# A change to a kernel

A Trainium2 kernel in raw Bass. Each change is traced through the code before it is run; then its result is given, and at the end why.

## The inputs

From the reference program:

~~~python
D_MODEL = 1024
BATCH = 1
SEQ = 256
DEPTH = 2
HEAD_DIM = 64
EPS = 1e-6
A_HEADS = 8
A_PATTERNS = ((128, 1), (512, 4), (2048, 16))
B_Q_HEADS = 8
B_KV_HEADS = 2
B_GROUP = B_Q_HEADS // B_KV_HEADS
B_WINDOW = 128
ATTN_BLOCK = 128
ROPE_THETA = 500000.0
ROT_DIM = HEAD_DIM // 4
C_HEADS = 8
C_KEY_DIM = D_MODEL // C_HEADS
C_VAL_DIM = D_MODEL // C_HEADS
C_CHUNK = 64
D_FF = (7 * D_MODEL) // 2
N_EXPERTS = 8
TOP_K = 2
MOE_BLOCK = 128
N_EVEN = (DEPTH + 1) // 2
N_ODD = DEPTH // 2
A_WIDTH = A_HEADS * HEAD_DIM
B_Q_WIDTH = B_Q_HEADS * HEAD_DIM
B_KV_WIDTH = B_KV_HEADS * HEAD_DIM
IN_ATTN = 3 * A_WIDTH + B_Q_WIDTH + 2 * B_KV_WIDTH
MIX_ATTN = A_WIDTH + B_Q_WIDTH
C_K_WIDTH = C_HEADS * C_KEY_DIM
C_V_WIDTH = C_HEADS * C_VAL_DIM
IN_REC = 2 * C_K_WIDTH + 2 * C_V_WIDTH
kernel_name = "hybrid_dilated_swa_hgrn2_moe"
~~~

The reference program's inputs, by name, type and shape:

~~~text
x: float32 [1, 256, 1024]
positions: int32 [1, 256]
g_mix: float32 [2, 1024]
g_ffn: float32 [2, 1024]
g_final: float32 [1024]
w_in_attn: float32 [1, 1024, 2304]
w_out_attn: float32 [1, 1024, 1024]
attn_sinks: float32 [1, 8]
w_in_rec: float32 [1, 1024, 4096]
rec_lower_bounds: float32 [2, 1024]
rec_norm_g: float32 [1, 1024]
w_out_rec: float32 [1, 1024, 1024]
w_gate_dense: float32 [1, 1024, 3584]
w_up_dense: float32 [1, 1024, 3584]
w_down_dense: float32 [1, 3584, 1024]
w_router: float32 [1, 1024, 8]
w_gate_moe: float32 [1, 8, 1024, 3584]
w_up_moe: float32 [1, 8, 1024, 3584]
w_down_moe: float32 [1, 8, 3584, 1024]
~~~

## The kernel

This version passes the check below. Parts that the changes do not touch are left out, as marked.

~~~python
from contextlib import ExitStack
import numpy as np
import concourse.bass as bass
from concourse import mybir
ALU = mybir.AluOpType
ACT = mybir.ActivationFunctionType
AX = mybir.AxisListType
F32 = mybir.dt.float32
F32R = mybir.dt.float32r
I32 = mybir.dt.int32
U32 = mybir.dt.uint32
U8 = mybir.dt.uint8
P = 128
TT = 2
TOK = P * TT
D = 1024
KC = D // P
# ... lines 18 to 24 left out
FF = 3584
NE = 8
CAP = 128
HALF = CAP // 2
UNIT = 2048
BLK = 512
RAW = 7
SPL = 3
FB = FF // BLK
FCH = FF // P
FFN_UNITS = 4 * FB + FCH // 2
# ... lines 36 to 40 left out
GATE, UP, TR, YB = 0, 2, 4, 6
# ... lines 42 to 51 left out
LAST = ((TR, TR + 1), (GATE, UP))
SMALL_FROM = 5
BEFORE_LOOP = ((0, False), (5, True), (1, False))
LOOP_PLACE = 2
BEHIND_LOOP = ((6, True), (3, False), (7, True), (4, False))
LAST_PLACE = 4
FIRST_BLOCK = (0, 4, 5, 2, 15, 1, 3, 14)
OVER_BLOCK = 6
LAST_BLOCK = FIRST_BLOCK[LAST_PLACE]
# ... lines 61 to 66 stand in the diff
    return 6 * g if g > 1 else 5 * g
OUT_R = ((0, 1), (6, 7))
class Tally:
    def __init__(self):
        self.count, self.per, self.var, self.rounds = {}, {}, None, 0
    def at(self, key, less=0):
        c = self.count.get(key, 0) - less
        p = self.per.get(key, 0)
# ... lines 75 to 78 left out
    def enter(self, var, per):
        self.var, self.per, self.start = var, per, dict(self.count)
    def leave(self, rounds):
        for k in set(self.count) | set(self.per):
            got = self.count.get(k, 0) - self.start.get(k, 0)
            assert got == self.per.get(k, 0), (k, got, self.per.get(k, 0))
# ... lines 85 to 93 left out
def build(nc, x, positions, g_mix, g_ffn, g_final, w_in_attn, w_out_attn, attn_sinks, w_in_rec,
          rec_lower_bounds, rec_norm_g, w_out_rec, w_gate_dense, w_up_dense, w_down_dense,
          w_router, w_gate_moe, w_up_moe, w_down_moe, out):
    ctx = ExitStack()
    with ctx:
# ... lines 99 to 102 left out
        raw = sb("raw", [P, RAW, UNIT])
        w_hi = sb("w_hi", [P, SPL, UNIT], F32R)
        w_lo = sb("w_lo", [P, SPL, UNIT], F32R)
        X = sb("X", [P, TT, D])
        U = sb("U", [P, TT, D])
        t_hi = sb("t_hi", [P, KC, TOK], F32R)
        t_lo = sb("t_lo", [P, KC, TOK], F32R)
# ... lines 110 to 112 left out
        ident = sb("ident", [P, P])
# ... lines 114 to 128 left out
        wr = sb("wr", [P, KC, NE])
# ... lines 130 to 151 left out
        bank = [ctx.enter_context(nc.psum_tensor(f"bank{i}", [P, BLK], F32)) for i in range(8)]
# ... lines 153 to 174 left out
        H = w_at(0, TT * FF).rearrange("p (t f) -> p t f", t=TT)
# ... lines 176 to 215 left out
        unit_done = sem("unit_done")
        full = [sem(f"full{i}") for i in range(8)]
        free = [sem(f"free{i}") for i in range(8)]
# ... lines 219 to 264 left out
        for b in range(FB):
# ... lines 266 to 276 left out
        U0 = len(stream)
        assert FFN_UNITS % RAW == 0 and FFN_UNITS % SPL == 0
        FILLS = {GATE: 4, GATE + 1: 3 + 1, UP: 4, UP + 1: 3 + 1, TR: 4, TR + 1: 3, YB: 1, YB + 1: 1}
        FULLS = {GATE + 1: 1, UP + 1: 1, TR: 4, TR + 1: 3}
        ROUND = dict([(f"fill{b}", c) for b, c in FILLS.items()] + [(f"full{b}", c) for b, c in FULLS.items()],
                     unit=FFN_UNITS)
# ... lines 283 to 288 left out
        def _(sp):
# ... lines 290 to 293 left out
            def load(src, k):
                seen = n.step("unit")
                if k >= RAW:
                    sp.wait_ge(lo_done, n.at("unit", RAW))
# ... lines 298 to 304 left out
                    sp.dma_start(dst[:, 0:2, :], src[:, 0:2, :]).then_inc(head_in, 16)
                    sp.dma_start(dst[:, 2:4, :], src[:, 2:4, :]).then_inc(loaded[0], 16)
                    return
                sp.dma_start(dst, src).then_inc(loaded[k % RAW], 16)
            for k, src in enumerate(stream):
# ... lines 310 to 321 stand in the diff
            def load_phase(e_down, e_next):
                at = U0 + GU
                for pair in range(2 * FB):
                    load_pair(e_next, pair, at)
                    at += 2
                    if pair >= LAG:
                        load(expert_unit(GU + pair - LAG, e_down), at)
                        at += 1
                for j in range(2 * FB - LAG, DOWN):
                    load(expert_unit(GU + j, e_down), at)
                    at += 1
            for pair in range(2 * FB):
                load_pair(0, pair, U0 + 2 * pair)
# ... lines 335 to 341 left out
            with sp.Fori(0, before) as i:
                n.enter(i, {"unit": FFN_UNITS})
                load_phase(sp.value_load(turn_of[0:1, bass.ds(i, 1)], min_val=0, max_val=NE - 1),
                           sp.value_load(turn_of[0:1, bass.ds(i + 1, 1)], min_val=0, max_val=NE - 1))
                n.leave(before)
            e_down = sp.value_load(turn_of[0:1, bass.ds(before, 1)], min_val=0, max_val=NE - 1)
# ... lines 348 to 351 left out
            for j in range(DOWN):
                load(expert_unit(GU + j, e_down), U0 + GU + j)
            ov = out[0].rearrange("(t p) d -> p t d", p=P)
            for t in range(TT):
                for m, ready in ((1, out_done), (0, out_left)):
                    ms = slice(m * BLK, (m + 1) * BLK)
# ... lines 358 to 361 left out
        def _(pool):
            pool.memset(ident[:], 0.0).then_inc(pool_seq, 1)
# ... lines 364 to 368 left out
            pool.affine_select(out=ident[:], in_=ident[:], compare_op=ALU.not_equal, fill=1.0, base=0,
# ... lines 370 to 385 left out
            for q in range(NE):
                pool.memset(tab[:, 0, q:q + 1], float(FIRST_BLOCK[q] * CAP - 1)).then_inc(tab_set, 1)
# ... lines 388 to 392 left out
            pool.memset(tab[:, 2, 0:SMALL_FROM], float(CAP)).then_inc(tab_set, 1)
            pool.memset(tab[:, 2, SMALL_FROM:NE], float(HALF)).then_inc(tab_set, 1)
# ... lines 395 to 405 left out
            pool.wait_ge(unit_done, 20)
            pool.memset(zeros, 0.0).then_inc(zero_set, 1)
            pool.wait_ge(zero_set, 1)
            for r in range(1, 2 * NE):
                pool.dma_start(sent[r * CAP:(r + 1) * CAP, :], zeros).then_inc(zeroed, 16)
            for r in (*range(OVER_BLOCK, OVER_BLOCK + NE), LAST_BLOCK):
                pool.dma_start(done[r * CAP:(r + 1) * CAP, :], zeros).then_inc(zeroed, 16)
            for q in range(SMALL_FROM, NE):
                r = FIRST_BLOCK[q] * CAP + HALF
                pool.dma_start(done[r:r + HALF, :], zeros[0:HALF]).then_inc(zeroed, 16)
            pool.wait_ge(zeroed, 16 * ZEROED)
            pool.dma_start(sent[2 * NE * CAP:, :], zeros).then_inc(y_stored, 16)
# ... lines 418 to 426 left out
            for j in range(4):
                pool.wait_ge(qp_done, j + 1)
                pair = [w[:, j * BLK:(j + 1) * BLK].rearrange("p (n two) -> p n two", two=2) for w in (qT, kT)]
# ... lines 430 to 503 left out
            pool.tensor_copy(gl[:].rearrange("p (t o) -> p t o", o=1),
                             gates[:, :, bass.ds(e_last, 1)]).then_inc(last_done, 1)
# ... lines 506 to 508 left out
            def fetch(lower, upper):
                pool.wait_ge(rows_sent, 16 * 2 * TT)
                pool.dma_start(xrow[0:HALF], sent_h[:, bass.ds(lower, 1), :]).then_inc(row_block, 16)
                pool.dma_start(xrow[HALF:CAP], sent_h[:, bass.ds(upper, 1), :]).then_inc(row_block, 16)
# ... lines 513 to 515 left out
            def store_small(half_block, halves_before):
                pool.dma_start(done_h[:, bass.ds(half_block, 1), :], ybuf[0:HALF]).then_inc(half_stored, 16)
# ... lines 518 to 525 left out
            pool.wait_ge(unit_done, U0 + GU - 1)
# ... lines 527 to 530 left out
            pool.wait_ge(unit_done, rounds_past)
# ... lines 532 to 538 left out
            with pool.Fori(0, before) as i:
                pool.wait_ge(unit_done, i * FFN_UNITS + (rounds_past + FFN_UNITS))
# ... lines 541 to 544 left out
                pool.dma_start(done_v[:, bass.ds(i + FIRST_BLOCK[LOOP_PLACE - 1], 1), :], ybuf).then_inc(y_stored, 16)
            for q in range(4):
                past = rounds_past + FFN_UNITS * (1 + q)
                if q < 3:
                    pool.wait_ge(unit_done, before * FFN_UNITS + past)
                    fetch(ahead_of[q + 1][0] + 1, ahead_of[q + 1][1] + 1)
                results_ready(before + (2 + q))
                if q == 0:
                    pool.dma_start(done_v[:, bass.ds(before + FIRST_BLOCK[LOOP_PLACE - 1], 1), :], ybuf).then_inc(y_stored, 16)
                elif q == 2:
                    pool.dma_start(done_v[:, bass.ds(ahead_of_third + 1, 1), :], ybuf).then_inc(y_stored, 16)
# ... lines 556 to 573 left out
        def _(act):
# ... lines 575 to 578 left out
            def wait_full(b):
                n.step(f"fill{b}")
                act.wait_ge(full[b], n.step(f"full{b}"))
            def wait_units(k, *banks):
                saw_product(*banks)
                act.wait_ge(unit_done, unit_at(k))
# ... lines 585 to 587 left out
            def saw_product(*banks):
                for b in banks:
                    n.step(f"fill{b}")
            def drained(*banks):
                for b in banks:
                    act.wait_ge(free[b], n.at(f"fill{b}"))
# ... lines 594 to 597 left out
            def split_to(k):
                while n.count.get("half", 0) < 2 * k:
                    at = n.count["half"] = n.count.get("half", 0) + 1
                    u, r = (at + 1) // 2, ((at + 1) // 2 - 1) % RAW
                    if at % 2:
                        n.step("unit")
                        n.step(f"loaded{r}", 16)
                        if u > 1:
                            act.wait_ge(loaded[r], n.at(f"loaded{r}"))
                        else:
                            act.wait_ge(head_in, 16)
                        if u > SPL:
                            act.wait_ge(unit_done, n.at("unit", SPL))
                        half = slice(0, UNIT // 2)
                        act.activation(w_hi[:, (u - 1) % SPL, half], raw[:, r, half], ACT.Copy).then_inc(hi_half, 1)
                    else:
                        if u == 1:
                            act.wait_ge(loaded[0], 16)
                        half = slice(UNIT // 2, UNIT)
                        act.activation(w_hi[:, (u - 1) % SPL, half], raw[:, r, half], ACT.Copy).then_inc(hi_done, 1)
# ... lines 618 to 656 left out
            def place(nb, b):
                to, src = proj_place(nb, 0, bank[b])
                act.activation(to, src, ACT.Copy, scale=ss[:, 0, 4:5]).then_inc(free[b], 1)
# ... lines 660 to 680 left out
            for s in range(AH + BH + 3):
                if s == 6:
                    wait_units(9, 3)
                    for t in range(TT):
                        to, src = proj_place(4, t, bank[3][:, t * 256:(t + 1) * 256])
# ... lines 686 to 735 left out
            def ffn_dense(base):
                for b in range(FB):
                    split_to(base + 4 * b + 5)
                    wait_units(base + 4 * b + 2, GATE, GATE + 1)
                    for t in range(TT):
                        act.activation(H[:, t, b * BLK:(b + 1) * BLK], bank[GATE + t][:], ACT.Silu,
                                       scale=ss[:, 1, 4 + t:5 + t]).then_inc(free[GATE + t], 1)
# ... lines 743 to 751 left out
            def hidden_hi(g):
                wait_full(TR + g % 2)
                act.activation(h_hi[:, g % 2, :], bank[TR + g % 2][:], ACT.Copy).then_inc(hh_done, 1)
            def hidden_beside(g):
                wait_full(TR + g % 2)
# ... lines 757 to 765 left out
            for j in range(4):
                saw_product(j)
                drained(j)
                if j == 0:
                    saw_product(6)
# ... lines 771 to 774 left out
            for j in range(4):
                saw_product(4 + j)
                drained(4 + j)
                act.activation(qT[:, j * BLK:(j + 1) * BLK], qT[:, j * BLK:(j + 1) * BLK],
                               ACT.Silu).then_inc(sg_done, 1)
                split_to(min(61 + j, 63) + SPL)
            def evict(nb):
                saw_product(2 * nb % 4, 2 * nb % 4 + 1)
                act.wait_ge(unit_done, 63 + 2 * nb + 2)
                cs = slice(nb % 2 * BLK, (nb % 2 + 1) * BLK)
                for t in range(TT):
                    act.activation((V if nb < 2 else U)[:, t, cs], bank[2 * nb % 4 + t][:],
                                   ACT.Copy if nb < 2 else ACT.Silu,
# ... lines 788 to 798 left out
            for i in range(LEVELS + 1):
                saw_product(level_bank(i, 0), level_bank(i, 1))
# ... lines 801 to 811 left out
            next_stage(3, 24, U0, OUT_R[0] + OUT_R[1])
            saw(0, 1)
            split_to(U0 + AHEAD)
# ... lines 815 to 818 left out
            def gather_hi(rows_t):
                for m, b in enumerate((GATE + 1, UP + 1)):
                    wait_full(b)
                    for c in range(4):
                        k = 4 * m + c
                        act.activation(rows_t[:, k, 0:CAP], bank[b][:, c * P:(c + 1) * P], ACT.Copy,
                                       scale=col[:, 24 + k:25 + k]).then_inc(th_done, 1)
# ... lines 826 to 837 stand in the diff
                act.wait_ge(unit_done, unit_at(to - SPL))
                if small:
                    hidden_beside(g)
                    split_to(to + 2)
                    hidden_hi_small(g)
                else:
                    hidden_hi(g)
            def left_results():
                act.wait_ge(y_stored, n.step("stored", 16))
                wait_units(start + FFN_UNITS, YB, YB + 1)
# ... lines 848 to 862 stand in the diff
                    hidden_hi(1)
                else:
                    split_to(start + behind_pair(2 * FB - 1) + SPL)
                    act.wait_ge(unit_done, unit_at(start + behind_pair(2 * FB - 1)))
                    gather_hi(t_hi)
# ... lines 868 to 875 stand in the diff
                phase(small)
                n.rounds += 1
            act.wait_ge(rounds_in, 1)
            before = act.value_load(nrounds[0:1, 0:1], min_val=1, max_val=NE + 1)
            with act.Fori(0, before) as i:
# ... lines 881 to 885 left out
            for _, small in BEHIND_LOOP[:-1]:
                phase(small, small and n.rounds == 5)
                n.rounds += 1
            hidden_hi(0)
            for g in range(2, 7):
                split_to(start + 2 * (g - 2) + 2 + SPL)
                act.wait_ge(unit_done, unit_at(start + 2 * (g - 2) + 2))
# ... lines 893 to 897 left out
            act.wait_ge(unit_done, unit_at(start + DOWN))
            act.activation(y_hi[1], bank[YB + 1][:].rearrange("p (c n) -> p c n", c=4), ACT.Copy).then_inc(yh_done, 1)
            saw_product(YB, YB + 1)
            def part_square(t, m):
                saw(LAST[t][m])
                drained(LAST[t][m])
                ms = slice(m * BLK, (m + 1) * BLK)
# ... lines 905 to 920 left out
        def _(dve):
# ... lines 922 to 925 left out
            def wait_full(b):
                n.step(f"fill{b}")
                dve.wait_ge(full[b], n.step(f"full{b}"))
            def wait_units(k, *banks):
                saw_product(*banks)
                dve.wait_ge(unit_done, unit_at(k))
# ... lines 932 to 934 left out
            def saw_product(*banks):
                for b in banks:
                    n.step(f"fill{b}")
            def drained(*banks):
                for b in banks:
                    dve.wait_ge(free[b], n.at(f"fill{b}"))
# ... lines 941 to 944 left out
            def split_to(k):
                while n.count.get("half", 0) < 2 * k:
                    at = n.count["half"] = n.count.get("half", 0) + 1
                    u = (at + 1) // 2
                    s, r = (u - 1) % SPL, (u - 1) % RAW
                    if at % 2:
                        dve.wait_ge(hi_half, n.step("unit"))
                        half = slice(0, UNIT // 2)
                        dve.tensor_tensor(w_lo[:, s, half], raw[:, r, half], w_hi[:, s, half].bitcast(F32),
                                          ALU.subtract).then_inc(lo_half, 1)
                    else:
                        dve.wait_ge(hi_done, n.at("unit"))
                        half = slice(UNIT // 2, UNIT)
                        dve.tensor_tensor(w_lo[:, s, half], raw[:, r, half], w_hi[:, s, half].bitcast(F32),
                                          ALU.subtract).then_inc(lo_done, 1)
# ... lines 960 to 985 left out
            dve.wait_ge(full[6], 1)
# ... lines 987 to 989 left out
            dve.wait_ge(full[7], 1)
# ... lines 991 to 1047 left out
            def place(nb, b):
                to, src = proj_place(nb, 1, bank[b])
                dve.tensor_scalar(to, src, ss[:, 0, 5:6], None, ALU.mult).then_inc(free[b], 1)
# ... lines 1051 to 1086 left out
            for s in range(AH + BH + 3):
# ... lines 1088 to 1093 left out
                if s < AH + BH:
                    k, g = s % 3, s >= AH
                    if s >= 3:
                        dve.wait_ge(full[PB], n.at(f"full{PB}"))
# ... lines 1098 to 1146 left out
            def add_halves(nb, banks):
                for c in range(2):
                    for t in range(TT):
                        cs = slice(c * 256, (c + 1) * 256)
                        xb = X[:, t, nb * BLK + c * 256:nb * BLK + (c + 1) * 256]
                        dve.tensor_tensor(xb, xb, bank[banks[t]][:, cs], ALU.add).then_inc(
# ... lines 1153 to 1156 left out
            def hidden_lo(g):
                wait_full(TR + g % 2)
                dve.wait_ge(hh_done, n.step("hh"))
                dve.tensor_tensor(h_lo[:, g % 2, :], bank[TR + g % 2][:], h_hi[:, g % 2, :].bitcast(F32),
                                  ALU.subtract).then_inc(free[TR + g % 2], 1)
            def hidden_sum(g):
                wait_full(TR + g % 2)
# ... lines 1164 to 1166 left out
            def hidden_lo_small(g):
                dve.wait_ge(hh_done, n.step("hh"))
                dve.tensor_tensor(h_pack[:, g % 2, :, 1, :], summed[:, g % 2], h_pack[:, g % 2, :, 0, :].bitcast(F32),
                                  ALU.subtract).then_inc(free[TR + g % 2], 1)
# ... lines 1171 to 1183 left out
            def h_block(b, t, up_bank, gate_bank, rs=None):
                drained(gate_bank)
                hb = H[:, t, b * BLK:(b + 1) * BLK]
                if rs is None:
                    dve.tensor_tensor(hb, hb, bank[up_bank][:], ALU.mult).then_inc(free[up_bank], 1)
                else:
                    dve.scalar_tensor_tensor(hb, bank[up_bank][:], rs, hb, ALU.mult, ALU.mult).then_inc(free[up_bank], 1)
            base = 13
            for b in range(FB):
# ... lines 1193 to 1203 left out
                wait_units(base + 4 * b + 4, UP, UP + 1)
# ... lines 1205 to 1213 left out
            wait_units(base + FFN_UNITS, YB + 1, GATE + 1)
# ... lines 1215 to 1318 left out
            def o_scaled(hf):
                drained(2 * hf, 2 * hf + 1)
                for t in range(TT):
                    f4 = 2 * t + hf
                    for c in range(4):
                        hd = 4 * hf + c
                        uv = U[:, t, hd * P:(hd + 1) * P]
# ... lines 1326 to 1401 left out
            def gather_lo(rows_t):
                for m, b in enumerate((GATE + 1, UP + 1)):
                    wait_full(b)
                    dve.wait_ge(th_done, n.step("th", 4))
                    for c in range(4):
                        k = 4 * m + c
                        ins = dve.scalar_tensor_tensor(
                            rows_t[:, k, CAP:2 * CAP], bank[b][:, c * P:(c + 1) * P], col[:, 24 + k:25 + k],
                            rows_t[:, k, 0:CAP].bitcast(F32), ALU.mult, ALU.subtract)
                    ins.then_inc(free[b], 1)
# ... lines 1412 to 1422 stand in the diff
                if small:
                    hidden_sum(g)
                    split_to(to + 2)
                    hidden_lo_small(g)
                else:
                    hidden_lo(g)
            def right_results():
                dve.wait_ge(y_stored, n.step("stored", 16))
                wait_units(start + FFN_UNITS, YB, YB + 1)
# ... lines 1432 to 1441 stand in the diff
                    hidden_lo(1)
                else:
# ... lines 1444 to 1454 stand in the diff
            dve.wait_ge(rounds_in, 1)
            before = dve.value_load(nrounds[0:1, 0:1], min_val=1, max_val=NE + 1)
            with dve.Fori(0, before) as i:
                n.enter(i, dict(ROUND, th=8, hh=7, stored=16))
                phase(False)
# ... lines 1460 to 1462 left out
            for _, small in BEHIND_LOOP[:-1]:
                phase(small, small and n.rounds == 5)
# ... lines 1465 to 1477 left out
            saw_product(YB, YB + 1)
# ... lines 1479 to 1502 left out
        def _(pe):
            n = Tally()
            def open_bank(b):
                last = n.at(f"fill{b}")
                n.step(f"fill{b}")
                if not (isinstance(last, int) and last == 0):
                    pe.wait_ge(free[b], last)
            def drained(*banks):
                for b in banks:
                    pe.wait_ge(free[b], n.at(f"fill{b}"))
            def unit():
                s = n.count.get("u", 0) % SPL
                n.count["u"] = n.count.get("u", 0) + 1
                pe.wait_ge(lo_half, n.step("unit"))
                return s
            def unit_rest():
                pe.wait_ge(lo_done, n.at("unit"))
            def triple(o, lh, ll, rh, rl, start, stop):
                pe.matmul(o, lh, rh, start=start, stop=False)
                pe.matmul(o, lh, rl, start=False, stop=False)
                return pe.matmul(o, ll, rh, start=False, stop=stop)
            def pair(o, packed, rh, rl, start, stop):
                pe.matmul(o, packed, rh, start=start, stop=False)
                return pe.matmul(o, packed, rl, start=False, stop=stop)
            def transposes(rows_of, halves=((), ()), parts=range(4), early=0):
                for j in parts:
# ... lines 1529 to 1538 left out
                    last.then_inc(full[TB[j]], 1)
            def cols_block(banks, tiles, n_cols=BLK, units=2, fresh=()):
                for b in banks:
                    open_bank(b)
                for h in range(units):
                    if fresh:
                        drained(*fresh[h * len(fresh) // 2:(h + 1) * len(fresh) // 2])
                    col_unit(banks, tiles, h, units, n_cols)
            def col_unit(banks, tiles, h, units, n_cols=BLK):
# ... lines 1548 to 1550 left out
                last.then_inc(unit_done, 1)
            def col_half(banks, t, h, units, s, n_cols=BLK, mixed=False, ks=None):
                per = KC // units
                for k in ks or range(per):
                    if k == per // 2:
                        unit_rest()
                    kk = h * per + k
# ... lines 1558 to 1568 left out
            pe.transpose(bank[6][:, 0:16], rows[0:16, :], ident[0:16, 0:16]).then_inc(full[6], 1)
# ... lines 1570 to 1573 left out
            pe.transpose(bank[7][:, 0:56], rows[:], ident[0:56, 0:56]).then_inc(full[7], 1)
# ... lines 1575 to 1577 left out
            def qk_transposes(j):
# ... lines 1579 to 1584 left out
                last.then_inc(full[QKT[j]], 1)
# ... lines 1586 to 1595 left out
            col_half([4, 5], 1, 1, 2, s).then_inc(unit_done, 1)
            def filler(s):
# ... lines 1598 to 1604 left out
                elif u == 8:
                    if t == 0:
                        open_bank(3)
                    for k in range(KC):
                        if k == KC // 2:
                            unit_rest()
                        ws = slice(k * 256, (k + 1) * 256)
# ... lines 1612 to 1620 left out
                if t == 1 and k1 == 4:
                    last.then_inc(unit_done, 1)
            def scores(h):
# ... lines 1624 to 1631 left out
                pr = slice(half * HD, (half + 1) * HD)
# ... lines 1633 to 1635 left out
                pe.matmul(bank[b][:, P:3 * P], qkT[pr, qc, P:TOK], qkT[pr, kc, :], start=True,
                          stop=True).then_inc(full[b], 1)
            slot = [0]
            for s in range(AH + BH + 3):
# ... lines 1640 to 1654 left out
                if 0 <= s - 2 < AH + BH:
# ... lines 1656 to 1658 left out
                    for m in range(3):
                        last = pe.transpose(bank[PB][:, m * P:(m + 1) * P], sc[:, h % 3, m * P:(m + 1) * P],
                                            ident[:])
                    last.then_inc(full[PB], 1)
# ... lines 1663 to 1674 left out
            s = unit()
            for t in range(TT):
                col_half(OUT_A[0], t, 1, 2, s, ks=range(3))
            drained(VB[1])
            for t in range(TT):
                last = col_half(OUT_A[0], t, 1, 2, s, ks=range(3, 4))
            last.then_inc(unit_done, 1)
            s = unit()
# ... lines 1683 to 1690 stand in the diff
                    for t in range(tiles):
# ... lines 1692 to 1697 stand in the diff
                per = 4 // tiles
                for u in range(per // 2):
                    s = unit()
                    for c in range(2):
                        if c:
                            unit_rest()
                        cc = u * 2 + c
                        for t in range(tiles):
                            for m in range(2):
                                hs = slice((cc * tiles + t) * P, (cc * tiles + t + 1) * P)
                                ws = slice(c * D + m * BLK, c * D + (m + 1) * BLK)
                                fin = g == groups - 1 and cc == per - 1
                                last = triple(bank[ybanks[2 * t + m]][:], h_hi[:, g % 2, hs], h_lo[:, g % 2, hs],
                                              w_hi[:, s, ws], w_lo[:, s, ws], g == 0 and cc == 0, fin)
                    last.then_inc(unit_done, 1)
# ... lines 1713 to 1719 stand in the diff
                    if c:
                        unit_rest()
                    hs = slice((u * 2 + c) * P, (u * 2 + c + 1) * P)
                    for m in range(2):
                        ws = slice(c * D + m * BLK, c * D + (m + 1) * BLK)
                        first, fin = j == 0 and c == 0, j == DOWN - 1 and c == 1
                        if small:
                            last = pair(bank[YB + m][:], h_hi[:, hp, hs], w_hi[:, s, ws], w_lo[:, s, ws], first, fin)
                        else:
                            last = triple(bank[YB + m][:], h_hi[:, hp, hs], h_lo[:, hp, hs], w_hi[:, s, ws],
                                          w_lo[:, s, ws], first, fin)
                last.then_inc(unit_done, 1)
            def last_down_unit():
                s = unit()
                for m in range(2):
                    for c in range(2):
                        if m < c:
                            unit_rest()
                        hs = slice((2 + c) * P, (3 + c) * P)
                        ws = slice(c * D + m * BLK, c * D + (m + 1) * BLK)
# ... lines 1740 to 1763 stand in the diff
            col_half([GATE, GATE + 1], 1, 0, 2, s)
            transposes(X, OUT_A, parts=(2, 3))
            open_bank(GATE)
            col_half([GATE, GATE + 1], 0, 0, 2, s).then_inc(unit_done, 1)
            drained(TB[2], TB[3])
            col_unit([GATE, GATE + 1], TT, 1, 2)
            for b in range(FB):
                if b:
                    cols_block([GATE, GATE + 1], TT)
                cols_block([UP, UP + 1], TT)
                if b == FB - 2:
                    for g in range(2):
                        hidden_transposes(g, TT)
            for b in (YB, YB + 1, GATE, GATE + 1):
                open_bank(b)
            for g in range(13):
                down_units(g, TT, (YB, YB + 1, GATE, GATE + 1), 14)
                if g + 2 < 14:
                    if g + 2 == 12:
                        drained(UP, UP + 1)
                    hidden_transposes(g + 2, TT)
            x_halves = ((YB, GATE), (YB + 1, GATE + 1))
            drained(TR + 1)
            s = unit()
            for m in range(2):
                for c in range(2):
                    if m < c:
                        unit_rest()
                    for t in range(TT):
                        if m == c == t == 1:
                            transposes(X, x_halves, parts=(0, 1), early=2)
                        hs = slice((c * TT + t) * P, (c * TT + t + 1) * P)
                        ws = slice(c * D + m * BLK, c * D + (m + 1) * BLK)
                        last = triple(bank[x_halves[m][t]][:], h_hi[:, 1, hs], h_lo[:, 1, hs], w_hi[:, s, ws],
                                      w_lo[:, s, ws], False, c == 1)
                last.then_inc((x_half, unit_done)[m], 1)
            for first in (0, 4):
                for j in range(4):
                    if first == 0 and j == 2:
                        pe.wait_ge(row_done, 2)
                        open_bank(7)
                        pe.matmul(bank[7][:, 0:TOK], ones[:], rs_row[:], start=True, stop=True).then_inc(full[7], 1)
                    if first == j == 0:
                        s = unit()
                        for part in range(4):
                            if part == 1:
                                transposes(X, x_halves, parts=(2, 3), early=4)
                            drained(TB[part])
                            if part == 2:
                                unit_rest()
                            if part == 0:
                                open_bank(0)
                                open_bank(6)
                            for c in range(2):
                                for k in (2 * part, 2 * part + 1):
                                    ws = slice(k * 256 + c * P, k * 256 + (c + 1) * P)
                                    last = triple(bank[6 * c][:, 0:TOK], w_hi[:, s, ws], w_lo[:, s, ws],
                                                  t_hi[:, k, :], t_lo[:, k, :], k == 0, k == KC - 1)
                        last.then_inc(unit_done, 1)
                        continue
                    open_bank(first + j)
                    s = unit()
                    for c in range(2):
                        for k in range(KC):
                            if k == KC // 2 and c == 0:
                                unit_rest()
                            ws = slice(k * 256 + c * P, k * 256 + (c + 1) * P)
                            last = triple(bank[first + j][:, c * TOK:(c + 1) * TOK], w_hi[:, s, ws], w_lo[:, s, ws],
                                          t_hi[:, k, :], t_lo[:, k, :], k == 0, k == KC - 1)
                    last.then_inc(unit_done, 1)
# ... lines 1834 to 1864 left out
            def own_products(j):
                pe.wait_ge(qk_done, j + 1)
                open_bank(OWN[j])
                pe.matmul(bank[OWN[j]][:], ones[:], aT[:, j * BLK:(j + 1) * BLK], start=True,
                          stop=True).then_inc(full[OWN[j]], 1)
# ... lines 1870 to 1872 left out
            def outputs(t):
# ... lines 1874 to 1876 left out
                for hf in range(2):
# ... lines 1878 to 1887 left out
                    last.then_inc(full[b], 1)
            own_products(0)
            own_products(1)
            for done in range(1, 33):
# ... lines 1892 to 1899 left out
                if done % 4 == 0:
                    last.then_inc(unit_done, 1)
# ... lines 1902 to 1915 left out
            for nb in range(2):
                for b in OUT_R[nb]:
                    open_bank(b)
                s = unit()
# ... lines 1920 to 1922 left out
                col_half(OUT_R[nb], 1, 0, 2, s).then_inc(unit_done, 1)
            drained(TB[2], TB[3])
            col_unit(OUT_R[0], TT, 1, 2)
            s = unit()
            col_half(OUT_R[1], 0, 1, 2, s)
            transposes(X, OUT_R, parts=(0, 1))
            col_half(OUT_R[1], 1, 1, 2, s).then_inc(unit_done, 1)
            def warm_up(count):
                s = n.count["u"] % SPL
                pe.wait_ge(lo_done, n.at("unit") + 1)
                for j in range(count):
                    pe.matmul(bank[YB][:], t_hi[:, j % 4, 0:P], w_hi[:, s, 0:BLK], start=True, stop=True)
# ... lines 1935 to 1937 left out
            for k in range(KC):
# ... lines 1939 to 1943 left out
                for t in range(TT):
                    for part in (t_hi, t_lo):
                        last = pe.matmul(bank[t][:, 0:2 * NE], part[:, k, t * P:(t + 1) * P], wr16[:, k, :],
                                         start=k == 0 and part is t_hi, stop=k == KC - 1 and part is t_lo)
                    if k == KC - 1:
                        last.then_inc(full[t], 1)
# ... lines 1950 to 1954 left out
            pe.matmul(bank[4][:, 0:2 * NE], ones[:], mk[:, 0:2, :], start=False, stop=True).then_inc(full[4], 1)
            pe.matmul(bank[5][:, 0:NE], ones[:], mk[:, 1, :], start=True, stop=False)
            pe.matmul(bank[5][:, 0:NE], ones[:], mk[:, 2, :], start=False, stop=True).then_inc(full[5], 1)
            warm_up(4)
            def gather():
                pe.wait_ge(s_done, TT)
                for m, b in enumerate((GATE + 1, UP + 1)):
# ... lines 1962 to 1967 left out
                    last.then_inc(full[b], 1)
            def row_transposes():
                pe.wait_ge(row_block, n.step("row", 32))
                for m, b in enumerate((GATE + 1, UP + 1)):
                    open_bank(b)
                    for c in range(4):
                        k = 4 * m + c
                        last = pe.transpose(bank[b][:, c * P:(c + 1) * P], xrow[:, k * P:(k + 1) * P], ident[:])
# ... lines 1976 to 1991 stand in the diff
                        open_bank(TR)
                        for t in range(TT):
                            one_hot = pe.transpose(bank[TR][:, t * P:(t + 1) * P], SL[:, t, :], ident[:])
                        one_hot.then_inc(full[TR], 1)
                    if at == 2 * FB - 1 and not last:
                        row_transposes()
                    if at == LAG:
                        open_bank(YB)
                        open_bank(YB + 1)
                    if at >= LAG:
                        down_unit(at - LAG, small_down)
# ... lines 2003 to 2009 stand in the diff
                block_pair(at, t_hi, False)
                if at == 2 * FB - 2:
                    row_transposes()
            phase(False, True, t_lo)
            phase(True, False, t_hi)
            pe.wait_ge(rounds_in, 1)
            before = pe.value_load(nrounds[0:1, 0:1], min_val=1, max_val=NE + 1)
            with pe.Fori(0, before) as i:
                n.enter(i, {k: c for k, c in dict(ROUND, row=32).items() if k[:4] != "full"})
                phase(False, False, t_hi)
                n.leave(before)
            phase(False, True, t_hi)
# ... lines 2022 to 2034 stand in the diff
                for t in range(TT):
                    open_bank(LAST[t][m])
                    pe.matmul(bank[LAST[t][m]][:].rearrange("p (c n) -> p c n", c=4), ST[:, t * P:(t + 1) * P],
                              y_hi[m], start=True, stop=False)
                drained(YB + m)
                for t in range(TT):
                    pe.matmul(bank[LAST[t][m]][:].rearrange("p (c n) -> p c n", c=4), ST[:, t * P:(t + 1) * P],
                              y_lo[m], start=False, stop=True).then_inc(full[LAST[t][m]], 1)
_INS = ["x", "positions", "g_mix", "g_ffn", "g_final", "w_in_attn", "w_out_attn", "attn_sinks", "w_in_rec",
        "rec_lower_bounds", "rec_norm_g", "w_out_rec", "w_gate_dense", "w_up_dense", "w_down_dense",
        "w_router", "w_gate_moe", "w_up_moe", "w_down_moe"]
# ... lines 2046 to 2061 left out
~~~

## The check

Each version is built for the chip and then run in the instruction-level simulator with its race detector on. The run must end, and the outputs must be finite and agree with the reference within bounds. A version can fail by a data race, a semaphore race, a deadlock, NaN or inf, wrong values, a read of memory that it has not written, or a refusal by the build. The simulator fills memory that was never written with NaN and refuses most reads of bytes that still belong to an earlier tile.

## Change 1, to the kernel above

~~~diff
--- before.py
+++ after.py
@@ -61,6 +61,7 @@
 GU = 4 * FB
 DOWN = FCH // 2
 LAG = 3
+WIDE = 3
 def behind_pair(pair):
     return 2 * (pair + 1) + max(0, pair - LAG)
 def group_at(g):
@@ -310,12 +311,15 @@
                 load(src, k)
             gv = w_gate_moe[0].rearrange("e (k p) f -> p e k f", p=P)
             uv = w_up_moe[0].rearrange("e (k p) f -> p e k f", p=P)
-            dv = w_down_moe[0].rearrange("e (u k p) n -> p e u k n", p=P, k=2)
+            dv = w_down_moe[0].rearrange("e (u p k) n -> p e u k n", p=P, k=2)
             def expert_unit(u, e):
-                if u >= 4 * FB:
-                    return dv[:, bass.ds(e, 1), u - 4 * FB]
-                b, h = u // 4, u % 2
-                return (gv, uv)[u % 4 // 2][:, bass.ds(e, 1), 4 * h:4 * h + 4, b * BLK:(b + 1) * BLK]
+                if u >= GU:
+                    return dv[:, bass.ds(e, 1), u - GU]
+                if u >= 8 * WIDE:
+                    h = u % 2
+                    return (gv, uv)[u % 4 // 2][:, bass.ds(e, 1), 4 * h:4 * h + 4, WIDE * 2 * BLK:]
+                w, h = u // 8, u % 4
+                return (gv, uv)[u % 8 // 4][:, bass.ds(e, 1), 2 * h:2 * h + 2, w * 2 * BLK:(w + 1) * 2 * BLK]
             def load_pair(e, pair, at):
                 for h in range(2):
                     load(expert_unit(2 * pair + h, e), at + h)
@@ -826,12 +830,15 @@
             gather_hi(t_hi)
             assert (n.count[f"fill{YB}"], n.count[f"fill{YB + 1}"]) == Y_FREED
             start = U0 + GU
-            def gate_rows(b, units):
+            def gate_rows(w, units):
+                banks = 2 if w < WIDE else 1
                 split_to(units + SPL)
-                wait_units(units, GATE + b % 2)
-                act.activation(H[:, 0, b * BLK:(b + 1) * BLK], bank[GATE + b % 2][:],
-                               ACT.Silu).then_inc(free[GATE + b % 2], 1)
-                saw_product(UP + b % 2)
+                for m in range(banks):
+                    b = 2 * w + m
+                    wait_units(units, GATE + m)
+                    act.activation(H[:, 0, b * BLK:(b + 1) * BLK], bank[GATE + m][:],
+                                   ACT.Silu).then_inc(free[GATE + m], 1)
+                    saw_product(UP + m)
             def hidden(g, small):
                 to = start + group_at(g) + SPL
                 split_to(to)
@@ -848,15 +855,18 @@
                 act.activation(ybuf[:, 0:BLK], bank[YB][:], ACT.Copy).then_inc(free[YB], 1)
                 n.count["half"] = 2 * (start + AHEAD)
             def phase(small, last=False):
-                for b in range(FB):
-                    if b < 2:
-                        hidden(b, small)
-                    gate_rows(b, start + behind_pair(2 * b))
-                    if last and b == 3:
+                for w in range(WIDE + 1):
+                    if w == 0:
+                        hidden(0, small)
+                        hidden(1, small)
+                    elif w < WIDE:
+                        hidden(2 * w, small)
+                    gate_rows(w, start + behind_pair(4 * w + 1 if w < WIDE else 4 * w))
+                    if w:
+                        hidden(2 * w + 1 if w < WIDE else 2 * w, small)
+                    if last and w == 1:
                         wait_full(TR)
                         act.activation(ST[:], bank[TR][:, 0:TOK], ACT.Copy).then_inc(free[TR], 1)
-                    if b > 1:
-                        hidden(b, small)
                 if last:
                     split_to(start + FFN_UNITS - 2 + SPL)
                     act.wait_ge(unit_done, unit_at(start + FFN_UNITS - 2))
@@ -868,8 +878,9 @@
                 split_to(start + FFN_UNITS + AHEAD)
                 left_results()
             act.activation(epsc[:, 2:3], epsc[:, 0:1], ACT.Silu)
-            for b in range(FB):
-                gate_rows(b, U0 + 4 * b + 2)
+            for w in range(WIDE):
+                gate_rows(w, U0 + 8 * w + 4)
+            gate_rows(WIDE, U0 + 8 * WIDE + 2)
             gather_hi(t_lo)
             split_to(start + AHEAD)
             for _, small in BEFORE_LOOP[:-1]:
@@ -1412,11 +1423,12 @@
             gather_lo(t_hi)
             split_to(U0 + AHEAD)
             start = U0 + GU
-            def up_rows(b, units):
+            def up_rows(w, units):
                 split_to(units + SPL)
-                saw_product(GATE + b % 2)
-                wait_units(units, UP + b % 2)
-                h_block(b, 0, UP + b % 2, GATE + b % 2)
+                for m in range(2 if w < WIDE else 1):
+                    saw_product(GATE + m)
+                    wait_units(units, UP + m)
+                    h_block(2 * w + m, 0, UP + m, GATE + m)
             def hidden(g, small):
                 to = start + group_at(g) + SPL
                 split_to(to)
@@ -1432,10 +1444,11 @@
                 dve.tensor_copy(ybuf[:, BLK:D], bank[YB + 1][:]).then_inc(free[YB + 1], 1)
                 n.count["half"] = 2 * (start + AHEAD)
             def phase(small, last=False):
-                for b in range(FB):
-                    hidden(b, small)
-                    up_rows(b, start + behind_pair(2 * b + 1))
-                    if last and b == 3:
+                for g in range(FB):
+                    hidden(g, small)
+                    if g % 2 or g == FB - 1:
+                        up_rows(g // 2, start + behind_pair(min(2 * g + 1, 2 * FB - 1)))
+                    if last and g == 3:
                         saw(TR)
                 if last:
                     split_to(start + FFN_UNITS - 2 + SPL)
@@ -1444,11 +1457,11 @@
                     gather_lo(t_hi)
                 split_to(start + FFN_UNITS + AHEAD)
                 right_results()
-            for b in range(FB):
-                if b == FB - 1:
-                    split_to(U0 + 4 * b + 2 + SPL)
-                    gather_lo(t_lo)
-                up_rows(b, U0 + 4 * b + 4)
+            for w in range(WIDE):
+                up_rows(w, U0 + 8 * w + 8)
+            split_to(U0 + 8 * WIDE + 2 + SPL)
+            gather_lo(t_lo)
+            up_rows(WIDE, U0 + GU)
             for _, small in BEFORE_LOOP[:-1]:
                 phase(small)
                 n.rounds += 1
@@ -1683,8 +1696,8 @@
             col_half(OUT_A[1], 0, 1, 2, s)
             transposes(X, OUT_A, parts=(0, 1))
             col_half(OUT_A[1], 1, 1, 2, s).then_inc(unit_done, 1)
-            def hidden_transposes(g, tiles, into=0):
-                b = TR + (g + into) % 2
+            def hidden_transposes(g, tiles):
+                b = TR + g % 2
                 open_bank(b)
                 per = 4 // tiles
                 for c in range(per):
@@ -1692,6 +1705,13 @@
                         f0 = (g * per + c) * P
                         last = pe.transpose(bank[b][:, (c * tiles + t) * P:(c * tiles + t + 1) * P],
                                             H[:, t, f0:f0 + P], ident[:])
+                last.then_inc(full[b], 1)
+            def expert_transposes(g, into=0):
+                b = TR + (g + into) % 2
+                open_bank(b)
+                rows_h = H[:, 0, g * BLK:(g + 1) * BLK].rearrange("p (u n k) -> p u k n", u=2, k=2)
+                for c in range(4):
+                    last = pe.transpose(bank[b][:, c * P:(c + 1) * P], rows_h[:, c // 2, c % 2, :], ident[:])
                 last.then_inc(full[b], 1)
             def down_units(g, tiles, ybanks, groups):
                 drained(TR + g % 2)
@@ -1713,7 +1733,7 @@
             def down_unit(j, small=False, into=0):
                 g, u = j // 2, j % 2
                 hp = (g + into) % 2
-                if u == 0:
+                if u == 0 and (into or g % 2 == 0 or g + 2 >= FB):
                     drained(TR + hp)
                 s = unit()
                 for c in range(2):
@@ -1740,24 +1760,21 @@
                         last = triple(bank[YB + m][:], h_hi[:, 1, hs], h_lo[:, 1, hs],
                                       w_hi[:, s, ws], w_lo[:, s, ws], False, c == 1)
                     last.then_inc((y_half, unit_done)[m], 1)
-            def expert_block(b, rows_t, packed=False, fresh=()):
-                open_bank(b)
-                for h in range(2):
-                    if fresh:
-                        drained(fresh[h])
-                    s = unit()
-                    for k in range(KC // 2):
-                        if k == KC // 4:
-                            unit_rest()
-                        kk = h * KC // 2 + k
-                        ws = slice(k * BLK, (k + 1) * BLK)
+            def expert_unit(to, kk, s, rows_t, packed):
+                n_cols = UNIT // len(kk)
+                for k in kk:
+                    at = k - kk[0]
+                    if at == len(kk) // 2:
+                        unit_rest()
+                    for m in range(n_cols // BLK):
+                        ws = slice(at * n_cols + m * BLK, at * n_cols + (m + 1) * BLK)
                         if packed:
-                            last = pair(bank[b][:], rows_t[:, kk, HALF:3 * HALF], w_hi[:, s, ws], w_lo[:, s, ws],
-                                        kk == 0, kk == KC - 1)
+                            last = pair(bank[to + m][:], rows_t[:, k, HALF:3 * HALF], w_hi[:, s, ws], w_lo[:, s, ws],
+                                        k == 0, k == KC - 1)
                         else:
-                            last = triple(bank[b][:], rows_t[:, kk, 0:CAP], rows_t[:, kk, CAP:2 * CAP],
-                                          w_hi[:, s, ws], w_lo[:, s, ws], kk == 0, kk == KC - 1)
-                    last.then_inc(unit_done, 1)
+                            last = triple(bank[to + m][:], rows_t[:, k, 0:CAP], rows_t[:, k, CAP:2 * CAP],
+                                          w_hi[:, s, ws], w_lo[:, s, ws], k == 0, k == KC - 1)
+                last.then_inc(unit_done, 1)
             open_bank(GATE + 1)
             drained(TB[0], TB[1])
             s = unit()
@@ -1976,16 +1993,24 @@
                     last.then_inc(full[b], 1)
             gather()
             def block_pair(at, rows_t, small):
-                b = at // 2
-                if at % 2:
-                    expert_block(UP + b % 2, rows_t, small)
+                if at < 4 * WIDE:
+                    to, packed, part, units, banks = (GATE, UP)[at % 4 // 2], small and at % 4 > 1, at % 2, 4, 2
                 else:
-                    expert_block(GATE + b % 2, rows_t, fresh=(GATE + 1, UP + 1) if b == 0 else ())
+                    to, packed, part, units, banks = (GATE, UP)[at % 2], small and at % 2 == 1, 0, 2, 1
+                if part == 0:
+                    for m in range(banks):
+                        open_bank(to + m)
+                per = KC // units
+                for h in (2 * part, 2 * part + 1):
+                    if at == 1 and h == 2:
+                        drained(UP + 1)
+                    s = unit()
+                    expert_unit(to, range(h * per, (h + 1) * per), s, rows_t, packed)
             def phase(small_down, small_next, rows_t, last=False):
                 before = n.count["u"]
                 for at in range(2 * FB):
-                    if at % 2 == 0:
-                        hidden_transposes(at // 2, 1)
+                    if at % 4 < 2 and at // 4 * 2 + at % 2 < FB:
+                        expert_transposes(at // 4 * 2 + at % 2)
                     block_pair(at, rows_t, small_next)
                     if last and at == 6:
                         pe.wait_ge(last_done, TT)
@@ -2003,7 +2028,7 @@
                 for j in range(2 * FB - LAG, DOWN):
                     if last and j == DOWN - 2:
                         drained(UP)
-                        hidden_transposes(0, 1, into=1)
+                        expert_transposes(0, into=1)
                     down_unit(j, small_down)
                 n.count["u"] = before
             for at in range(2 * FB):
@@ -2022,13 +2047,13 @@
             phase(True, False, t_hi)
             phase(False, True, t_hi)
             phase(True, False, t_hi, last=True)
-            hidden_transposes(1, 1, into=1)
+            expert_transposes(1, into=1)
             open_bank(YB)
             open_bank(YB + 1)
             for j in range(DOWN - 1):
                 down_unit(j, into=1)
                 if j % 2 and j // 2 + 2 < FB:
-                    hidden_transposes(j // 2 + 2, 1, into=1)
+                    expert_transposes(j // 2 + 2, into=1)
             last_down_unit()
             for m in range(2):
                 pe.wait_ge(yh_done, m + 1)
~~~

### Trace

1. Hunks in order.
 - `WIDE = 3` added.
 - SP: `dv` becomes `(u p k)`; `expert_unit` gives units of 2 k-rows × 1024 columns for u < 24, and 4 × 512 for 24..27.
 - ACT: `gate_rows` takes w and drains GATE and GATE+1; `phase` and the preamble are reordered.
 - DVE: `up_rows`, `phase` and the preamble likewise for UP and UP+1.
 - PE: `expert_transposes` added with a strided read of H; `down_unit` skips some `drained(TR + hp)`; `expert_block` becomes `expert_unit`; `block_pair`, `phase` and the tail calls follow.

2. Weight stream against consumer. GU = 28, FB = 7, DOWN = 14, FFN_UNITS = 42. Pair 0 loads u = 0,1: gate, k 0..3, columns 0..1023. Pair 1 loads u = 2,3: gate, k 4..7. Pairs 2,3 (u = 4..7) give `u % 8 // 4 = 1`, up. Pair 12 gives u = 24,25: gate columns 3072..3583; pair 13 is up. In `block_pair`, at 0,1 use GATE, 2,3 use UP, 12 GATE, 13 UP, with per = 2 or 4. The layouts match. `unit_rest` falls at k index 1 of 2 or 2 of 4, both column 1024, the half boundary of the split. The destination reshape in `load` is left out, but down units already arrive as 2 × 1024 through the same function.

3. Does the new down order match the hidden order? `dv` puts row f = 256u + 2p + k on partition p. `rearrange("p (u n k) -> p u k n", u=2, k=2)` with n = 128 takes column 512g + 256u + 2n + k, so transpose c = 2u + k leaves partition n holding the same f. `down_unit` reads `(u * 2 + c) * P`, so the contraction pairs equal f. `last_down_unit` with `(2 + c) * P` agrees. The dense FFN keeps `hidden_transposes`. The step of two elements stays inside one partition, which the Trainium skill allows for later dimensions.

4. Fill counts per round. GATE: w = 0,1,2 and the narrow block, 4; GATE+1: 3 plus the gather, 4; UP the same. TR gets g = 0,2,4,6 and TR+1 gets 1,3,5. PE transposes at at = 0,1,4,5,8,9,12; at = 13 gives g = 7 and is skipped. These equal `FILLS`, and ACT and DVE step both GATE+m and UP+m.

5. Gathered rows: are k 0..7 ready when read? k 0..3 come from GATE+1, and `open_bank(GATE + 1)` at at = 0 waits its gather's free, which `gather_lo` gives after hi and lo. k 4..7 come from UP+1; at = 1, h = 2 has `drained(UP + 1)`. The old `fresh` waits are replaced one for one.

6. Unit numbers in a phase: down j0 is unit 9, j1 12, j2 15, j3 18, j4 21, j5 24, j6 27, j7 30, j8 33, j9 36, j10 39, and j11..13 are 40..42. `group_at(2..6)` = 12, 18, 24, 30, 36, each the last down unit reading the h slot that `hidden(g)` overwrites. No overwrite is early.

7. Removed drain: does anything order h slot 1 before j2 (g = 1) and j6 (g = 3)? j2 runs at at = 5, after `expert_transposes(3)`, whose `open_bank(TR + 1)` waits for g = 1's free. DVE gives that free in `hidden_lo`, after `hh_done` from ACT. j6 runs at at = 9, after `expert_transposes(5)` waited for g = 3. g = 5 keeps its drain since 5 + 2 ≥ 7. The small variant frees in `hidden_lo_small`, also after `hh_done`.

8. H overwrite: `gate_rows(w)` writes blocks 2w and 2w+1 of the next expert. It waits `behind_pair(4*w+1)` = 4, 14, 26, and 35 for the narrow one. Transposes of 2w and 2w+1 were issued before those units, and the skill says matmuls complete in program order. H read by transposes next phase: blocks 0..3 follow later openings of UP and UP+1; block 4 follows the narrow opening of UP; block 5 follows `row_transposes` opening UP+1; block 6 follows the next w = 0 opening of UP. At the last expert `drained(UP)` waits the narrow `h_block`, which DVE issues after UP+1's, as in the old sequence of blocks 5 then 6.

9. Deadlock, plain phase. ACT: hidden 0, hidden 1 (unit 5), gate 0 (4), hidden 2 (12), gate 1 (14), hidden 3 (18), hidden 4 (24), gate 2 (26), hidden 5 (30), gate 3 (35), hidden 6 (36). Unit 5 opens UP, freed in the previous phase. Unit 10 opens GATE after gate 0's silu. Unit 16 opens UP after DVE's `up_rows(0, 8)`. Unit 28 needs `up_rows(1, 20)`, which precedes DVE's hidden 4. Unit 37 needs `up_rows(2, 32)`, before hidden 6. DVE's `up_rows(0)` needs hi split to 11; ACT gets there inside hidden 2's `split_to(start + 15)`, whose last unit waits only for unit 12. No cycle.

10. Small phase: `split_to(to + 2)` makes hidden g wait for units 2, 7, 14, 20, 26, 32, 38. Unit 7 precedes j0; unit 14 precedes j2; unit 20 precedes j4; unit 26 needs `expert_transposes(5)` and g = 3, done; unit 32 precedes j8; unit 38 needs `up_rows(2)`, already run. Each is reachable.

11. The last phase puts the one-hot into TR at at = 6, and ACT now copies ST after hidden 3. Does unit 20 depend on that copy? The one-hot's `open_bank(TR)` needs g = 2 only; j3, then units 19 and 20, do not wait on TR. j4 (unit 21) has `drained(TR)` and waits for ST, after hidden 3 has passed on unit 20. TR order is 0, 2, one-hot, 4, 6; DVE's `saw(TR)` at g = 3 comes before hidden 4, keeping the counts.

12. Preamble: gate waits 4, 12, 20, 26; up waits 8, 16, 24, 28; `split_to` asks units + 3 each time. ACT reaching 15 in the second `gate_rows` needs unit 12, whose GATE was freed by the first. PE's `row_transposes` after at = 12 opens UP+1 after `up_rows(2)`; DVE runs `gather_lo(t_lo)` before `up_rows(WIDE)`, matching PE.

13. PSUM and packing: the two open groups lie in separate banks, each with start at k == 0 and stop at 7, so neither clears the other's bits. `packed` applies to UP only, as before. ACT reads GATE+1 after the gate units, while PE fills UP.

14. Weighing: the riskiest new access is `down_unit` reading h slot 1 without its own drain; `open_bank(TR + 1)` in `expert_transposes` closes it. The tight small-phase wait for unit 20 also holds. What remains is only left-out code such as the destination shape in `load`. The forecast is a pass.

Verdict before the run: it passes the check (chance of passing: 87 in 100).

### Result

The version passed the check. It also gave the right result on a Trainium2 chip.

## Why change 1 passed

A near version deadlocked:

~~~text
DeadlockException: Deadlock detected!
simulate(): machine quiescent with 15 timeline(s) still parked — deadlock:
  Core 0: DVE waits for ACT, ACT waits for PE, PE waits for DVE.
  The program has branches, so an instruction said to be still to come may never run.
  Core 0: DVE is stuck at I-7252 (TensorTensor, kernel.py:964): hi_half (Sem118) is 120 and must be >= 121. ACT I-3617 (Activation, kernel.py:616) w
~~~

From that version to this one:

~~~diff
--- before.py
+++ after.py
@@ -1734,5 +1734,5 @@
                 g, u = j // 2, j % 2
                 hp = (g + into) % 2
-                if u == 0:
+                if u == 0 and (into or g % 2 == 0 or g + 2 >= FB):
                     drained(TR + hp)
                 s = unit()
~~~

The fragile place is `down_unit`'s wait on hidden slot 1. Pairs 0, 1 and 2 are units 1 to 6; j0 is unit 9, j1 12, j2 15 and j3 18. `block_pair` now fills two 512-column blocks from each wide unit, and PE issues `expert_transposes(3)` at at = 5, before j2 (g = 1). `drained(TR + hp)` waits for every fill so far, so an unconditional drain at j2 would also want the free of g = 3. That comes from `hidden_lo(3)`, after ACT's `hidden(3)`, which needs unit 18, and splitting ahead to it needs unit 15, j2 itself. PE, DVE and ACT then close a ring; the near version's message names it, with DVE stuck at `hi_half` 120 of 121. That the stuck pair is j2 against g = 3 is likely, since the message is cut and U0 is not printed. j6 (unit 27) after `expert_transposes(5)` would do the same.

The condition `u == 0 and (into or g % 2 == 0 or g + 2 >= FB)` skips the drain for g = 1 and 3. Safety holds because `open_bank(TR + 1)` in `expert_transposes(3)` or `(5)` has already waited for the free of g = 1 or 3. In the kernel before the change, g = 3 was transposed at at = 6, after j2. The rule is from the code.

The trace in hindsight. Step 7 decided it: it found that `open_bank(TR + 1)` already waits for the free of g = 1 and g = 3, so the skipped drains lose nothing. It tested only that the removal is safe, not that keeping the drain would deadlock. Step 6's overwrite waits, 12, 18, 24, 30 and 36, supply the other half. Step 2's claim about `load` rested on left-out lines, as it said. The pass settles the tight waits of steps 9 to 12 for the simulator, and the stated chip run gave the right result.

To carry over. When transposes into a double-buffered bank move ahead of a consumer, check whether that consumer's counted `drained` now includes a later fill that itself waits for the consumer, and whether the earlier `open_bank` already gives the order needed.
